# A change to a kernel

A Trainium2 kernel in raw Bass. Each change is traced through the code before it is run; then its result is given, and at the end why.

## The inputs

From the reference program:

~~~python
D_MODEL = 1024
BATCH = 1
SEQ = 512
DEPTH = 1
CHUNK = 64
QBLK = 128
N_HEADS_A = 4
HEAD_DIM_A = 64
V_DIM_A = 2 * HEAD_DIM_A
ATTN_WIDTH = N_HEADS_A * V_DIM_A
CONV_WIDTH = D_MODEL // 2
CONV_K = 31
N_REL_BUCKETS = 32
REL_MAX_DIST = 128
N_GROUPS = 8
EXPERTS_PER_GROUP = 8
N_EXPERTS = N_GROUPS * EXPERTS_PER_GROUP
TOP_K = 2
D_EXPERT = D_MODEL // 2
MOE_BLK = 128
EPS = 1e-6
Q_COLS = N_HEADS_A * 2 * HEAD_DIM_A
K_COLS = N_HEADS_A * 2 * HEAD_DIM_A
V_COLS = ATTN_WIDTH
GLU_COLS = 2 * CONV_WIDTH
GATE_COLS = 2 * D_MODEL
IN_COLS = Q_COLS + K_COLS + V_COLS + GLU_COLS + GATE_COLS
kernel_name = "hybrid_diffattn_conformer_hmoe_block"
_drawn_inputs = setup_inputs
def setup_inputs(seed: int = 0) -> dict:
    key = jax.random.key(seed)
    ks = jax.random.split(key, 26)
    def nrm(k, shape, scale):
        return jax.random.normal(k, shape, jnp.float32) * scale
    L, D = DEPTH, D_MODEL
    return {
        "x": nrm(ks[0], (BATCH, SEQ, D), 1.0),
        "w_in": nrm(ks[1], (L, D, IN_COLS), D ** -0.5),
        "lambda_q1": nrm(ks[2], (L, HEAD_DIM_A), 0.1),
        "lambda_k1": nrm(ks[3], (L, HEAD_DIM_A), 0.1),
        "lambda_q2": nrm(ks[4], (L, HEAD_DIM_A), 0.1),
        "lambda_k2": nrm(ks[5], (L, HEAD_DIM_A), 0.1),
        "g_subln": 1.0 + nrm(ks[6], (L, V_DIM_A), 0.02),
        "rel_bias": nrm(ks[7], (N_REL_BUCKETS, N_HEADS_A), 0.2),
        "w_attn_up": nrm(ks[8], (L, ATTN_WIDTH, D), ATTN_WIDTH ** -0.5),
        "w_dw": nrm(ks[9], (L, CONV_K, CONV_WIDTH), CONV_K ** -0.5),
        "b_dw": nrm(ks[10], (L, CONV_WIDTH), 0.02),
        "g_conv_ln": 1.0 + nrm(ks[11], (L, CONV_WIDTH), 0.02),
        "b_conv_ln": nrm(ks[12], (L, CONV_WIDTH), 0.02),
        "w_conv_pw2": nrm(ks[13], (L, CONV_WIDTH, D), CONV_WIDTH ** -0.5),
        "b_conv_pw2": nrm(ks[14], (L, D), 0.02),
        "w_out": nrm(ks[15], (L, D, D), D ** -0.5),
        "g_mix": 1.0 + nrm(ks[16], (L, D), 0.02),
        "g_ffn": 1.0 + nrm(ks[17], (L, D), 0.02),
        "w_router_group": nrm(ks[18], (L, D, N_GROUPS), D ** -0.5),
        "b_router_group": nrm(ks[19], (L, N_GROUPS), 0.01),
        "w_router_expert": nrm(ks[20], (L, D, N_EXPERTS), D ** -0.5),
        "b_router_expert": nrm(ks[21], (L, N_EXPERTS), 0.01),
        "w_exp_gate": nrm(ks[22], (L, N_EXPERTS, D, D_EXPERT), D ** -0.5),
        "w_exp_up": nrm(ks[23], (L, N_EXPERTS, D, D_EXPERT), D ** -0.5),
        "w_exp_down": nrm(ks[24], (L, N_EXPERTS, D_EXPERT, D), D_EXPERT ** -0.5),
        "g_final": 1.0 + nrm(ks[25], (D,), 0.02),
    }
def setup_inputs(seed=0):
    import zlib
    import numpy as np
    out = dict(_drawn_inputs(seed))
    spreads = {}
    factors = {'g_subln': 10.534,
     'g_conv_ln': 13.082,
     'b_conv_ln': 13.62,
     'b_conv_pw2': 10.194,
     'b_router_group': 25.118,
     'b_router_expert': 30.363,
     'g_final': 7.924,
     'lambda_k2': 2.728,
     'g_ffn': 5.582}
    for name, (base, spread) in spreads.items():
        noise = np.random.default_rng([zlib.crc32(name.encode()), seed]).standard_normal(out[name].shape)
        drawn = base * np.exp(spread * noise) if base else spread * noise
        out[name] = __import__('jax').numpy.asarray(drawn.astype(out[name].dtype))
    for name, factor in factors.items():
        out[name] = (out[name] * factor).astype(out[name].dtype)
    return out
~~~

## The kernel

This version passes the check below. Parts that the changes do not touch are left out, as marked.

~~~python
import math
from contextlib import ExitStack
import numpy as np
import concourse.bass as bass
from concourse import mybir
F32 = mybir.dt.float32
I32 = mybir.dt.int32
U32 = mybir.dt.uint32
F32R = mybir.dt.float32r
ALU = mybir.AluOpType
ACT = mybir.ActivationFunctionType
X = mybir.AxisListType.X
P = 128
SEQ, D = 512, 1024
T = SEQ // P
KD = D // P
# ... lines 17 to 19 left out
KC = CW // P
# ... lines 21 to 23 left out
GROUPS, EPG = 8, 8
NE = GROUPS * EPG
DE = 512
BLK = 32
NG = P // BLK
NBUF = 3
LEAD = NBUF
STATIC = 4096.0
MAXPOS = 162
# ... lines 33 to 35 left out
QCOLS = D // NG
# ... lines 37 to 53 left out
for _n, _w in [("ident", P), ("ones", P), ("pos", BLK), ("slot", 1), ("bucket", 5 * P), ("before", P), ("block", MAXPOS),
               ("flip", P), ("lane8", EPG), ("mask", P), ("turn", MAXPOS), ("class_before", NE), ("class_of", NBUF),
               ("class", 1), ("base", 1), ("expert", 1), ("blocks_min", 1), ("movable", 1), ("tie_row", NE), ("tie", 1),
               ("opposite", 1), ("pos_static", BLK)]:
# ... lines 58 to 73 left out
def constants():
# ... lines 75 to 82 left out
    put("before", p < np.arange(P)[None])
    put("ones", np.ones((P, P)))
    put("pos", np.tile(np.arange(BLK), (P, 1)))
    put("slot", p % BLK - BLK * LEAD)
# ... lines 87 to 105 left out
    put("expert", (number % GROUPS * EPG + number // GROUPS)[:, None])
    put("pos_static", np.tile(STATIC + np.arange(BLK), (P, 1)))
    put("lane8", np.tile(np.arange(EPG), (P, 1)))
# ... lines 109 to 140 left out
AT = {key: n for n, key in enumerate(PLAN)}
CHUNKS = ["glu_b", "glu_a", "q", "k", "v", "g0", "g1", "g2", "g3", "pw2", "up", "o0"]
# ... lines 143 to 145 left out
PLACE = {"glu_b": 0, "glu_a": 1, "q": 0, "k": 1, "v": 0, "g0": 1, "g1": 0, "g2": 1, "g3": 0,
# ... lines 147 to 157 left out
def conv_groups():
    done, groups = [0] * KC, []
    def take(n, upto):
        group = []
        for _ in range(n):
            c = min(range(upto), key=lambda i: done[i])
            group.append((done[c], c))
            done[c] += 1
# ... lines 166 to 171 left out
CONV_AT = {op: n for n, op in enumerate(op for group in CONV for op in group)}
def block_kernel(nc, a, out):
    def ap(name):
        return a[name]
    bias_dram = nc.dram_tensor("bias_rows", [HEADS, 5 * P], F32, kind="Internal").ap()
    with ExitStack() as ctx:
# ... lines 178 to 185 left out
        def sem(name):
            return ctx.enter_context(nc.semaphore(name))
# ... lines 188 to 201 left out
        weights = sb("weights", [P, 6 * NBUF, 4, DE])
# ... lines 203 to 217 left out
        router_w = sb("router_w", [P, (KD + 1) * (GROUPS + NE)])
        w_r = router_w[:, 0:KD * (GROUPS + NE)].rearrange("p (c n) -> p c n", c=KD)
        b_r = router_w[:, KD * (GROUPS + NE):]
        vec = sb("vec", [P, NVEC])
        taps = sb("taps", [P, KC, TAPS])
        def const(name, rows=P):
            at, w = CONST[name]
            return consts[0:rows, at:at + w]
# ... lines 226 to 267 left out
        onehot2 = working(2 * T * BLK).rearrange("p (t k s) -> p t k s", t=T, k=2)
        onehots = [working(T * BLK).rearrange("p (t s) -> p t s", t=T) for _ in range(NBUF)]
        rows_sb = working(QCOLS)
        hTb = working(QCOLS)
        gsig, act, actT = working(P), working(P), working(P)
        y_sb = [working(QCOLS) for _ in range(NBUF)]
        w_rows = [router_w[:, 0:SEQ], g_ffn[:, 0:SEQ], g_ffn[:, SEQ:2 * SEQ]]
        g_fin = weights[:, 0, 0:2, :].rearrange("p a n -> p (a n)")
# ... lines 276 to 290 left out
        def late_temp(*shape, rows=P):
            return split_view(working(math.prod(shape))[0:rows], shape)
        NR = GROUPS + NE
        logits = split_view(g_ffn[:, 0:T * NR], (T, NR))
        sel = late_temp(T, GROUPS, EPG)
        hot_e = [split_view(onehot2.rearrange("p t k s -> p (t k s)"), (T, NE)), split_view(w_rows[2][:, 0:T * NE], (T, NE))]
        hot_sum = split_view(y_sb[1], (T, NE))
        hot_c = split_view(w_rows[2][:, T * NE:2 * T * NE], (T, NE))
        own, first_b = late_temp(MAXPOS, rows=NE), late_temp(P, rows=NE)
        row_key, cmp, perm, perm_t = (late_temp(NE, rows=NE) for _ in range(4))
        order_cmp, load_hot, nblk_b = (late_temp(NE, rows=NE) for _ in range(3))
        ps_all = ps("all", [P, 8, 512])
        pair_a, ps_s, pair_b, pair_c = (ps_all[:, 2 * n:2 * n + 2, :] for n in range(4))
        bank = [pair_a[:, 0, :], pair_a[:, 1, :], pair_b[:, 0, :]]
        ps_t, ps_o, ps_oT = pair_b[:, 1, :], pair_c[:, 0, :], pair_c[:, 1, :]
        e1_inverse = ps_s[:, 0, 0:1]
        ln_rstd = ps_oT
        conv_sum = [ps_s[:, 0, :], ps_s[:, 1, :], ps_t[:, :], ps_o[:, :]]
        ps_gu, ps_actT = bank[0], bank[0][:, 2 * P:]
        ps_rows, ps_hTb = bank[1], bank[1][:, QCOLS:]
        ps_y, ps_second = ps_s[:, 0, :], ps_s[:, 1, :]
        ps_d, ps_w = pair_b, pair_c
        ps_tables, ps_ranks, ps_loads = ps_oT, ps_o, ps_t[:, 2 * P:]
        ps_add = [bank[2], ps_t, ps_o, ps_oT]
        LAST = (2, 3, 0, 1)
        pairs = [pair_a, ps_s, pair_b, pair_c]
        def rows_of(t):
            return pairs[t].rearrange("p a n -> p (a n)")
        hx_bank = [ps_t, ps_o, ps_oT, ps_s[:, 0, :], ps_s[:, 1, :], bank[2], ps_t, ps_o]
        def xT_bank(n):
            return (pair_a, pair_b)[n // 2 % 2][:, n % 2, :]
# ... lines 322 to 325 left out
        in_x = [sem(f"in_x{t}") for t in range(T)]
# ... lines 327 to 357 left out
        hot_ready, count_done, rank_done = sem("hot_ready"), sem("count_done"), sem("rank_done")
        ranks_in, ranked = sem("ranks_in"), sem("ranked")
        nblk_ready, turns_done = sem("nblk_ready"), sem("turns_done")
        first_ready, first_done = sem("first_ready"), sem("first_done")
        tables_in, tables_done = sem("tables_in"), sem("tables_done")
        xT_done, xT_ready = sem("xT_done"), sem("xT_ready")
        d_spread, d_done, w_spread, w_done, list_ready = (sem("d_spread"), sem("d_done"), sem("w_spread"), sem("w_done"),
# ... lines 365 to 370 stand in the diff
        hTb_done, hTb_ready = sem("hTb_done"), sem("hTb_ready")
        gsig_ready, act_ready = sem("gsig_ready"), sem("act_ready")
        actT_done, actT_ready = sem("actT_done"), sem("actT_ready")
        y_ready = sem("y_ready")
        listed, place_free = sem("listed"), sem("place_free")
        loop_v = sem("loop_v")
        in_gfin = sem("in_gfin")
        step_done, z_ready, z_sq, z_rms, fin_ready, out_done = sem("step_done"), sem("z_ready"), sem("z_sq"), sem("z_rms"), sem("fin_ready"), sem("out_done")
        col = [0]
        def cols(n):
# ... lines 381 to 383 left out
        ssq, rms, rstd = cols(T), cols(T), cols(T)
        lam_dot, lam_e, neg_lam, gsub = cols(2), cols(2), cols(1), cols(1)
        nmax, esum, eratio = cols(4), cols(2 * HEADS * T), cols(2)
        osq, orms, orstd, esum_rec = cols(HEADS * T), cols(HEADS * T), cols(HEADS * T), cols(HEADS * T)
        ssq2, rms2, rstd2 = cols(T), cols(T), cols(T)
        ssq3, rms3, rstd3 = cols(T), cols(T), cols(T)
        wts = cols(2 * T)
        dest = cols(2 * T)
        def small_temp(*shape, rows=P):
            return split_view(cols(math.prod(shape))[0:rows], shape)
        static_at = small_temp(T, NBUF)
        g_e, hot_g, hot_1, hot_2, le = (small_temp(T, EPG) for _ in range(5))
        gbest, code, m1, m2, d_e, gden, eden = (small_temp(T) for _ in range(7))
        ekey, rank_e, eblk, expert_r, blocks, used = (small_temp(1, rows=NE) for _ in range(6))
        unused, first_pos, turn_lo, turn_hi, rounds, own_turns = (small_temp(1, rows=NE) for _ in range(6))
        load_no, load_next, free_after = (small_temp(1, rows=NE) for _ in range(3))
        own_hot, ecmp = small_temp(NBUF, rows=NE), small_temp(SEQ // BLK, rows=NE)
        first_of, rank_of, steps_of, pos_of, slot_of = (small_temp(2 * T) for _ in range(5))
        steps = hot_c.rearrange("p t e -> p (t e)")[:, 0:2 * T * (SEQ // BLK)].rearrange("p (j n) -> p j n", j=2 * T)
        tables = consts[0:1, BUCKET:BUCKET + NTABLE].bitcast(I32)
        loads_at = tables[:, 0:MAXPOS]
# ... lines 405 to 418 left out
        def static_expert(n):
            return slice(NE - 1 - n, NE - n)
        def expert_of(n):
            o = NE - 1 - n
            return o % GROUPS * EPG + o // GROUPS
# ... lines 424 to 428 left out
        def chunk_ready(eng, name):
            before = [c for c in CHUNKS[:CHUNKS.index(name)] if PLACE[c] == PLACE[name]]
            eng.wait_ge(in_ring[PLACE[name]], 16 * (len(before) + 1))
        def tile_ready(eng, kind, m):
            eng.wait_ge(tile_done, AT[kind, m] + 1)
        def copied(kind, m):
            return bank_out[AT[kind, m] % NBANK]
        def tile_out(eng, kind, m):
            eng.wait_ge(copied(kind, m), AT[kind, m] // NBANK + 1)
        def bank_of(kind, m):
            return bank[AT[kind, m] % NBANK]
        STEPS = HEADS * T
# ... lines 441 to 447 stand in the diff
                src = {"g_mix": "g_mix", "b_pw2": "b_conv_pw2", "b_dw": "b_dw", "g_ln": "g_conv_ln",
                       "b_ln": "b_conv_ln", "g_sub": "g_subln"}[name]
# ... lines 450 to 457 stand in the diff
                if name == "up":
                    tile_ready(sp, *PIECE_TILE[-1])
                elif before:
                    tile_ready(sp, *LAST_TILE[before[-1]])
                if name in ("up", "pw2"):
                    src = ap("w_attn_up" if name == "up" else "w_conv_pw2")[0].rearrange("(c p) n -> p c n", p=P)
                    sp.dma_start(chunk(name), src).then_inc(in_ring[PLACE[name]], 16)
                else:
                    sp.dma_start(chunk(name), chunk_src[name]).then_inc(in_ring[PLACE[name]], 16)
                if name == "glu_b":
                    sp.dma_start(consts[:, P:], ap("consts")[:, P:]).then_inc(in_const2, 16)
                    for j, lam in enumerate(("lambda_q1", "lambda_k1", "lambda_q2", "lambda_k2")):
                        sp.dma_start(lam_in[:, j, :], ap(lam)[0].partition_broadcast(P)).then_inc(in_bcast, 16)
                if name == "q":
                    sp.dma_start(g_ffn[:, :], ap("g_ffn")[0].partition_broadcast(P)).then_inc(in_router, 16)
                    sp.dma_start(b_r[:, 0:GROUPS], ap("b_router_group")[0].partition_broadcast(P)).then_inc(in_router, 16)
                    sp.dma_start(b_r[:, GROUPS:], ap("b_router_expert")[0].partition_broadcast(P)).then_inc(in_router, 16)
                    sp.dma_start(w_r[:, :, 0:GROUPS],
                                 ap("w_router_group")[0].rearrange("(p c) n -> p c n", c=KD)).then_inc(in_router, 16)
                    sp.dma_start(w_r[:, :, GROUPS:],
# ... lines 478 to 481 left out
            def load_third(base, i, e):
                at = slice(base + 2 * i, base + 2 * i + 2) if isinstance(base, int) else bass.ds(base + 2 * i, 2)
                dst = weights[:, at, :, :]
                if i < 2:
                    sp.dma_start(dst.rearrange("p a c n -> p (a c n)"),
                                 (wg, wu)[i][e].rearrange("e p n -> (e p) n")).then_inc(in_w[i], 16)
                else:
                    sp.dma_start(dst.rearrange("p a c n -> p a (c n)"),
                                 wd[e].rearrange("e p h n -> (e p) h n")).then_inc(in_w[i], 16)
            def load_first(n, i):
                if n:
                    sp.wait_ge(in_w[i], 16 * n)
                load_third(6 * n, i, slice(expert_of(n), expert_of(n) + 1))
# ... lines 495 to 497 left out
            for t in range(T):
                sp.dma_start(x[:, t, :], ap("x")[0, t * P:(t + 1) * P, :]).then_inc(in_x[t], 16)
            load_first(0, 1)
            tile_ready(sp, *LAST_TILE["up"])
            load_first(0, 2)
            tile_ready(sp, "out", 2 * T - 1)
            load_first(0, 0)
            load_first(1, 1)
# ... lines 506 to 514 stand in the diff
                base = sp.value_load(base_at[0:1, bass.ds(n, 1)], min_val=0, max_val=6 * (NBUF - 1))
                free = sp.value_load(free_at[0:1, bass.ds(n, 1)], min_val=1, max_val=MAXPOS)
                return bass.ds(e, 1), base, free
            def load_gate_up(n, e, base, free):
                sp.wait_ge(in_w[0], 16 * n)
                sp.wait_ge(gu_done, free)
                sp.sem_inc(place_free, 1)
                load_third(base, 0, e)
                sp.wait_ge(in_w[1], 16 * n)
                load_third(base, 1, e)
            def load_down(n, e, base, free):
                sp.wait_ge(down_done, free)
                sp.wait_ge(in_w[2], 16 * n)
                load_third(base, 2, e)
            n_loads = sp.value_load(loads_i, min_val=NBUF + 1, max_val=NE)
# ... lines 530 to 533 left out
            last = sp.value_load(last_round, min_val=2, max_val=ROUNDS - 1)
            sp.wait_ge(gu_done, NBUF * last + 1)
            sp.dma_start(g_fin, ap("g_final").partition_broadcast(P)).then_inc(in_gfin, 16)
            for n, t in enumerate(LAST):
# ... lines 538 to 541 left out
        def _(pool):
# ... lines 543 to 555 left out
            for n in range(len(PIECES)):
# ... lines 557 to 560 left out
                if n == 3:
                    pool.wait_ge(bias_out, 16)
                    for h in range(HEADS):
                        row = bias_dram[h, 0:SEQ]
                        pool.dma_start(strip[:, h, :],
                                       bass.AP(tensor=row.tensor, offset=row.offset, ap=[[1, P], [1, SEQ]]))\
# ... lines 567 to 570 left out
            def wide_part(name, j, high, n, low):
                pool.wait_ge(high, n)
                at = slice(j * P, (j + 1) * P)
# ... lines 574 to 596 left out
        def _(act_e):
            n_link = [0]
            def link(ins):
                n_link[0] += 1
                ins.then_inc(link_s, 1)
                act_e.wait_ge(link_s, n_link[0])
# ... lines 603 to 606 left out
            for t in range(T):
                if t % 2 == 0:
                    act_e.wait_ge(in_x[t + 1], 16)
# ... lines 610 to 637 left out
            for n, (name, m) in enumerate(GLU):
# ... lines 639 to 675 left out
            def keep_o(s):
                act_e.wait_ge(o_done, s + 1)
                act_e.activation(o_raw[:, s, :], ps_o[:, 0:P], ACT.Copy).then_inc(o_copied, 1)
                if s >= 2:
                    act_e.wait_ge(o_sq, s - 1)
                act_e.activation(osq_junk[:, s % 2, :], ps_o[:, 0:P], ACT.Square,
                                 scale=VD ** -0.5, accum_out=osq[:, s:s + 1]).then_inc(o_sq, 1)
            def silu(c):
                act_e.wait_ge(ln_ready, c + 1)
                act_e.activation(conv[:, c, :], conv[:, c, :], ACT.Silu,
# ... lines 686 to 719 left out
            def wide_high_part(name, j, high):
                chunk_ready(act_e, name)
                at = slice(j * P, (j + 1) * P)
# ... lines 723 to 781 left out
            act_e.activation(g_e, g_e, ACT.Exp).then_inc(g_exp, 1)
            act_e.wait_ge(e_exp_in, 1)
            act_e.activation(d_e, d_e, ACT.Exp).then_inc(e_exp, 1)
            def copy_rows(p):
                act_e.wait_ge(rows_done, p + 1)
                act_e.activation(rows_sb, ps_rows[:, 0:QCOLS], ACT.Copy).then_inc(rows_ready, 1)
            def rows_to_block(p):
# ... lines 789 to 795 stand in the diff
                act_e.wait_ge(actT_done, p + 1)
                act_e.activation(actT, ps_actT[:, 0:P], ACT.Copy).then_inc(actT_ready, 1)
                if more:
                    rows_to_block(p + 1)
                else:
                    act_e.activation(rms3[:, 0:1], eps_col, ACT.Sqrt, bias=eps_col).then_inc(table_set, 1)
                act_e.wait_ge(down_done, p + 1)
                act_e.activation(y_sb[c], ps_y[:, 0:QCOLS], ACT.Copy).then_inc(y_ready, 1)
            copy_rows(0)
            rows_to_block(0)
            position(0, 0)
            position(1, 1)
            for done, banks, rows in ((d_done, ps_d, d_list), (w_done, ps_w, w_list)):
                for k in range(2):
                    act_e.wait_ge(done, k + 1)
                    act_e.activation(rows[:, k, :], banks[:, k, :], ACT.Copy).then_inc(list_ready, 1)
            position(2, 2)
            act_e.wait_ge(listed, 1)
            last = act_e.value_load(last_round, min_val=2, max_val=ROUNDS - 1)
            with act_e.Fori(1, last) as r:
                for c in range(NBUF):
                    position(NBUF * r + c, c)
            for c in range(NBUF):
                position(NBUF * last + c, c, more=c < NBUF - 1)
# ... lines 820 to 822 left out
            for n, t in enumerate(LAST):
# ... lines 824 to 829 left out
        def _(dve):
            n_link = [0]
            def link(ins):
                n_link[0] += 1
                ins.then_inc(link_v, 1)
                dve.wait_ge(link_v, n_link[0])
            dve.memset(small[:, 511:512], EPS).then_inc(eps_set, 1)
            def square_x(t):
                dve.wait_ge(in_x[t], 16)
# ... lines 839 to 899 left out
            def add_bias(s):
# ... lines 901 to 903 left out
                link(dve.tensor_tensor(
                    ps_s[:, :, 0:n], ps_s[:, :, 0:n],
                    strip[:, h, SEQ - n:SEQ].unsqueeze(1).to_broadcast([P, 2, n]), ALU.add))
# ... lines 907 to 988 left out
            for t in range(T):
                dve.wait_ge(in_x[t], 32)
# ... lines 991 to 1004 left out
            NR = GROUPS + NE
            dve.wait_ge(logits_done, 1)
            lg = ps_s[:, 0, 0:T * NR].rearrange("p (t n) -> p t n", n=NR)
            link(dve.tensor_tensor(logits, lg, b_r.unsqueeze(1).to_broadcast([P, T, NR]), ALU.add))
            def over(v, n):
                return v.unsqueeze(2).to_broadcast([P, v.shape[1], n])
            def first_max(values, best, code, hot):
                link(dve.tensor_reduce(best, values, X, ALU.max))
                link(dve.tensor_tensor(hot, values, over(best, EPG), ALU.is_equal))
                link(dve.scalar_tensor_tensor(out=hot, in0=hot, scalar=-float(EPG), in1=lane8, op0=ALU.mult, op1=ALU.add))
                link(dve.tensor_reduce(code, hot, X, ALU.min))
                link(dve.tensor_tensor(hot, hot, over(code, EPG), ALU.is_equal))
            lane8 = const("lane8").unsqueeze(1).to_broadcast([P, T, EPG])
            first_max(logits[:, :, 0:GROUPS], gbest, code, hot_g)
            dve.tensor_tensor(g_e, logits[:, :, 0:GROUPS], over(gbest, EPG), ALU.subtract).then_inc(g_exp_in, 1)
            group_hot = hot_g.unsqueeze(3).to_broadcast([P, T, GROUPS, EPG])
            link(dve.tensor_tensor(sel, logits[:, :, GROUPS:].rearrange("p t (g j) -> p t g j", g=GROUPS), group_hot,
                                   ALU.mult))
            link(dve.tensor_reduce(le, sel.rearrange("p t g j -> p t j g"), X, ALU.add))
            first_max(le, m1, code, hot_1)
# ... lines 1025 to 1034 stand in the diff
            numbers, ones_e = const("block", NE), const("ones", NE)
            def static_places():
                at = slice(NE - NBUF, NE)
                link(dve.scalar_tensor_tensor(out=static_at, in0=hot_sum[:, :, at], scalar=STATIC, in1=ranks[:, :, at],
                                              op0=ALU.mult, op1=ALU.add))
            def static_onehot(p):
                pos = const("pos_static").unsqueeze(1).to_broadcast([P, T, BLK])
                dve.tensor_tensor(onehots[p], over(static_at[:, :, NBUF - 1 - p], BLK), pos,
                                  ALU.is_equal).then_inc(hot_b, 1)
            def rank_experts():
# ... lines 1045 to 1050 left out
                link(dve.tensor_scalar(ecmp, numbers[:, 0:SEQ // BLK], float(BLK), ps_t[0:NE, 0:1], ALU.mult, ALU.is_lt))
# ... lines 1052 to 1081 left out
            def take_loads():
# ... lines 1083 to 1085 left out
                link(dve.tensor_scalar(loads_at, ps_loads[0:1, 0:MAXPOS], 1.0, None, ALU.max))
                dve.engine_nop().then_inc(listed, 1)
            def place_rows():
                for k in range(2):
                    link(dve.tensor_tensor(hot_c, hot_e[k], ranks, ALU.mult))
                    link(dve.tensor_reduce(rank_of.rearrange("p (t k) -> p t k", k=2)[:, :, k], hot_c, X, ALU.add))
                    link(dve.tensor_tensor(hot_c, hot_e[k],
                                           ps_tables[:, 64:64 + NE].unsqueeze(1).to_broadcast([P, T, NE]), ALU.mult))
                    link(dve.tensor_reduce(first_of.rearrange("p (t k) -> p t k", k=2)[:, :, k], hot_c, X, ALU.add))
                link(dve.tensor_scalar(slot_of, rank_of, 1.0 / BLK, None, ALU.mult))
                link(dve.tensor_tensor(steps, over(slot_of, SEQ // BLK),
                                       const("block")[:, 0:SEQ // BLK].unsqueeze(1).to_broadcast([P, 2 * T, SEQ // BLK]),
# ... lines 1098 to 1102 left out
                link(dve.scalar_tensor_tensor(out=slot_of, in0=steps_of, scalar=-float(BLK), in1=rank_of,
                                              op0=ALU.mult, op1=ALU.add))
                link(dve.scalar_tensor_tensor(out=dest, in0=pos_of, scalar=float(BLK), in1=slot_of,
                                              op0=ALU.mult, op1=ALU.add))
                dve.tensor_scalar(dest, dest, -float(BLK * LEAD), None, ALU.add).then_inc(loop_v, 1)
# ... lines 1108 to 1116 left out
            def spread(rows, values, made):
                for k in range(2):
                    one = values.rearrange("p (t k) -> p t k", k=2)[:, :, k]
                    dve.tensor_tensor(rows[:, k, :].rearrange("p (t s) -> p t s", t=T), over(one, P),
                                      ident.unsqueeze(1).to_broadcast([P, T, P]), ALU.mult).then_inc(made, 1)
            hot_k = onehot2.rearrange("p t k s -> p (t k) s")
            def next_onehot(c, p):
                dve.wait_ge(loop_v, 2 * p + 1)
                dve.wait_ge(hot_b, p + LEAD - 1)
                dve.tensor_tensor(hot_k, over(dest, BLK), pos8, ALU.is_equal).then_inc(loop_v, 1)
                dve.wait_ge(loop_v, 2 * p + 2)
                dve.tensor_tensor(onehots[c], onehot2[:, :, 0, :], onehot2[:, :, 1, :], ALU.add).then_inc(hot_b, 1)
                dve.tensor_scalar(dest, dest, -float(BLK), None, ALU.add).then_inc(loop_v, 1)
            def weigh_slots(p, c):
                dve.wait_ge(loop_w, 3 * p + 1)
                dve.wait_ge(w_ready, p + 1)
# ... lines 1133 to 1137 left out
                dve.tensor_tensor(w_rows[c], w_rows[c], ps_second, ALU.add).then_inc(w_ready, 1)
                dve.tensor_scalar(slot_at, slot_at, float(BLK), None, ALU.add).then_inc(loop_w, 1)
            def add_half(number, half, banks):
                dve.wait_ge(sums_done, number)
                for g in range(NG):
                    rows = add_rows(2 * g + half)
                    ins = dve.tensor_tensor(rows, rows, banks[g].rearrange("p (t s) -> p t s", t=T), ALU.add)
                ins.then_inc(sums_added, 1)
            def gate_and_up(p):
                dve.wait_ge(gsig_ready, p + 1)
                dve.tensor_tensor(act, gsig, ps_gu[:, P:2 * P], ALU.mult).then_inc(act_ready, 1)
            dve.wait_ge(rank_done, 1)
# ... lines 1150 to 1164 left out
            dve.sem_inc(loop_v, 2)
# ... lines 1166 to 1171 left out
            dve.sem_inc(loop_w, 1)
            dve.sem_inc(w_ready, 1)
# ... lines 1174 to 1176 left out
            dve.sem_inc(sums_added, 2)
            def add_sums(r):
                add_half(2 * r, 0, ps_add)
                add_half(2 * r + 1, 1, ps_add)
            last = dve.value_load(last_round, min_val=2, max_val=ROUNDS - 1)
            with dve.Fori(1, last) as r:
                for c in range(NBUF):
                    p = NBUF * r + c
                    gate_and_up(p)
                    next_onehot((c + 2) % NBUF, p)
# ... lines 1187 to 1199 stand in the diff
                link(dve.reciprocal(rstd3[:, t:t + 1], rms3[:, t:t + 1]))
                dve.scalar_tensor_tensor(out=x[:, t, :], in0=rows_of(t), scalar=rstd3[:, t:t + 1], in1=g_fin,
                                         op0=ALU.mult, op1=ALU.mult).then_inc(fin_ready, 1)
            dve.wait_ge(in_gfin, 16)
            for n, t in enumerate(LAST):
                final_norm(n, t)
        @block.tensor
        def _(pe):
# ... lines 1208 to 1213 left out
            def split_columns(kind, m, n):
# ... lines 1215 to 1224 left out
                for i, (w, rows) in enumerate(passes):
                    if n == 0 and i == 1:
                        pe.wait_ge(w_split, 1)
                    for c in range(KD):
# ... lines 1229 to 1232 left out
                        last = mm(dst[:, :], w[:, c, :], rows[:, c, :],
# ... lines 1234 to 1263 left out
            for n, (name, m) in enumerate(GLU):
# ... lines 1265 to 1273 left out
            for t in range(T):
                dst = open_tile("v", t)
                for i, (rows, w) in enumerate([(hT, w_high["v"]), (hT, w_low["v"]), (hT_low, w_high["v"])]):
                    for c in range(KD):
                        last = mm(dst[:, :], rows[:, c, t * P:(t + 1) * P], w[:, c, :],
# ... lines 1279 to 1300 left out
            def products(s):
# ... lines 1302 to 1305 left out
                for j in range(i + 1):
                    tile_out(pe, "v", j)
                    last = mm(ps_o[:, 0:P], aT[:, s % 2, j * P:(j + 1) * P],
                              v_sb[:, j, h * VD:(h + 1) * VD], start=j == 0, stop=j == i)
                last.then_inc(o_done, 1)
            for s in range(STEPS + 1):
# ... lines 1312 to 1316 left out
                if s == 5:
                    dst = open_tile("mean", 0)
                    for c in range(KC):
                        last = mm(dst[:, :], const("ones"), conv[:, c, :], start=c == 0, stop=c == KC - 1)
                    last.then_inc(tile_done, 1)
                if s == 8:
                    dst = open_tile("var", 0)
                    for c in range(KC):
                        pe.wait_ge(sq_ready, c + 1)
                        last = mm(dst[:, :], const("ones"), sq2[:, c % 2, :], start=c == 0, stop=c == KC - 1)
# ... lines 1327 to 1344 left out
            def split_wide(kind, m, name, j, rows_high, rows_low, high, low, n, low_rows, n_rows):
                dst = open_tile(kind, m)
                at = slice(j * P, (j + 1) * P)
# ... lines 1348 to 1365 left out
            NR = GROUPS + NE
# ... lines 1367 to 1381 left out
            def out_tile(t, half):
                dst = open_tile("out", 2 * t + half)
                rows = slice(t * P, (t + 1) * P)
                pe.wait_ge(out_w_high, 4 * half + 4)
                for c in range(KD):
                    if t + half == 0:
                        pe.wait_ge(m_high, c + 1)
                    mm(dst[:, :], gates_r[:, KD + c, rows], out_high(half, c)[:, 0, :], start=c == 0, stop=False)
                pe.wait_ge(out_w_low, 4 * half + 4)
                for c in range(KD):
                    mm(dst[:, :], gates_r[:, KD + c, rows], out_low(half)[:, c, :], start=False, stop=False)
                for c in range(KD):
                    if t + half == 0:
                        tile_out(pe, "ya", c)
                    last = mm(dst[:, :], gates_r[:, c, rows], out_high(half, c)[:, 0, :], start=False, stop=c == KD - 1)
# ... lines 1397 to 1408 left out
            ones, before = const("ones"), const("before")
            for n in range(2 * T):
                if n >= 4:
                    pe.wait_ge(xT_ready, n - 3)
                for c in range(4):
                    at = (n % 2 * 4 + c) * P
                    last = pe.transpose(xT_bank(n)[:, c * P:(c + 1) * P], x[:, n // 2, at:at + P], ident)
                last.then_inc(xT_done, 1)
            for _ in range(KEEP_BUSY):
# ... lines 1418 to 1433 stand in the diff
                    for g in range(NG):
                        last = mm(ps_rows[g * BLK:(g + 1) * BLK, 0:QCOLS], onehots[c][:, t, :],
                                  h2[:, t, g * QCOLS:(g + 1) * QCOLS], start=t == 0, stop=t == T - 1)
                last.then_inc(rows_done, 1)
            def transpose_rows(p):
                pe.wait_ge(rows_ready, p + 1)
                for c in range(2):
                    last = pe.transpose(ps_hTb[:, c * P:(c + 1) * P], rows_sb[:, c * P:(c + 1) * P], ident)
                last.then_inc(hTb_done, 1)
            def gate_up(p, c, loads):
                pe.wait_ge(hTb_ready, p + 1)
                pe.wait_ge(in_w[0], 16 * loads)
                pe.wait_ge(in_w[1], 16 * loads)
                for r in range(KD):
                    rows = hTb[:, r % 2 * P + r // 2 * BLK:r % 2 * P + (r // 2 + 1) * BLK]
                    at = 6 * c + r // 4
                    for g in range(NG):
                        cols = slice(g // 2 * 256 + g % 2, g // 2 * 256 + 256, 2)
                        last = mm(ps_gu[g * BLK:(g + 1) * BLK, 0:2 * P].rearrange("p (a n) -> p a n", a=2),
                                  rows, weights[:, at:at + 3:2, r % 4, cols], start=r == 0, stop=r == KD - 1)
                last.then_inc(gu_done, 1)
            def transpose_act(p):
                pe.wait_ge(act_ready, p + 1)
                pe.transpose(ps_actT[:, 0:P], act, ident).then_inc(actT_done, 1)
            def down(p, c, loads):
                pe.wait_ge(actT_ready, p + 1)
                pe.wait_ge(in_w[2], 16 * loads)
                for k in range(NG):
                    for g in range(NG):
                        last = mm(ps_y[g * BLK:(g + 1) * BLK, 0:QCOLS], actT[:, k * BLK:(k + 1) * BLK],
                                  weights[:, 6 * c + 4 + k // 2, k % 2 * 2 + g // 2, g % 2 * QCOLS:(g % 2 + 1) * QCOLS],
                                  start=k == 0, stop=k == NG - 1)
                last.then_inc(down_done, 1)
            def rank_rows():
# ... lines 1468 to 1470 left out
                mm(ps_tables[0:NE, 128:128 + NE], ones[0:NE, 0:NE], cmp, start=True, stop=True).then_inc(ranked, 1)
# ... lines 1472 to 1480 left out
            def load_rows():
                pe.wait_ge(tables_in, 1)
                for n, column in enumerate((expert_r, const("base", NE), free_after)):
                    mm(ps_tables[0:1, 256 + n * NE:256 + (n + 1) * NE], column, load_hot, start=True, stop=True)
                mm(ps_tables[0:1, 256 + 3 * NE:257 + 3 * NE], rounds, ident[0:NE, 0:1], start=True, stop=True)
                mm(ps_tables[0:1, 257 + 3 * NE:258 + 3 * NE], used, ones[0:NE, 0:1], start=True, stop=True)
                mm(ps_loads[0:1, 0:MAXPOS], load_next, own, start=True, stop=True).then_inc(tables_done, 1)
            def spread_rows():
                for spread, done, banks, rows in ((d_spread, d_done, ps_d, d_list), (w_spread, w_done, ps_w, w_list)):
                    for k in range(2):
                        pe.wait_ge(spread, k + 1)
                        mm(banks[:, k, :], ones, rows[:, k, :], start=True, stop=True).then_inc(done, 1)
            def sum_experts(half, banks):
                for j in range(NBUF):
                    for g in range(NG):
                        rows = slice(g * BLK, (g + 1) * BLK)
                        last = mm(banks[g], y_sb[j][rows, half * P:(half + 1) * P], w_rows[j][rows, :],
                                  start=j == 0, stop=j == NBUF - 1)
                last.then_inc(sums_done, 1)
            def sum_round(n, half, banks):
                if half == 0:
                    pe.wait_ge(y_ready, NBUF * n)
                    pe.wait_ge(w_ready, NBUF * n + 1)
                pe.wait_ge(sums_added, 2 * n + half)
                pe.sem_inc(sums_begun, 1)
                sum_experts(half, banks)
            def lead(p):
                gate_up(p, p, p + 1)
                if p == 0:
                    turns_of_classes()
                gather(p + 1, (p + 1) % NBUF)
                if p == 0:
# ... lines 1513 to 1521 stand in the diff
            rank_rows()
            transpose_rows(0)
            for p in range(LEAD):
                lead(p)
# ... lines 1526 to 1545 stand in the diff
                    position(r, c)
            def turn_back(t, halves):
                for half in halves:
                    for c in range(4 * half, 4 * half + 4):
                        mm(pairs[t][:, half, c % 4 * P:(c % 4 + 1) * P], x[:, t, c * P:(c + 1) * P], ident,
                           start=c % 4 == 0, stop=False, is_transpose=True)
            def add_rows_of(c, places, stop=False):
                for t, g in places:
                    rows = slice(g * BLK, (g + 1) * BLK)
                    done = mm(pairs[t][:, g // 2, g % 2 * QCOLS:(g % 2 + 1) * QCOLS], w_rows[c][rows, t * P:(t + 1) * P],
                              y_sb[c][rows, :], start=False, stop=stop)
                return done
# ... lines 1558 to 1590 stand in the diff
_INS = ["x", "w_in", "lambda_q1", "lambda_k1", "lambda_q2", "lambda_k2", "g_subln", "rel_bias", "w_attn_up", "w_dw",
        "b_dw", "g_conv_ln", "b_conv_ln", "w_conv_pw2", "b_conv_pw2", "w_out", "g_mix", "g_ffn", "w_router_group",
        "b_router_group", "w_router_expert", "b_router_expert", "w_exp_gate", "w_exp_up", "w_exp_down", "g_final"]
def kernel(**inputs):
    import concourse.bacc as bacc
    from concourse.bass_utils import run_bass_kernel_spmd
    nc = bacc.Bacc("TRN2", target_bir_lowering=False, num_devices=1)
    arrays, a = {}, {}
# ... lines 1599 to 1608 left out
~~~

## The check

Each version is built for the chip and then run in the instruction-level simulator with its race detector on. The run must end, and the outputs must be finite and agree with the reference within bounds. A version can fail by a data race, a semaphore race, a deadlock, NaN or inf, wrong values, a read of memory that it has not written, or a refusal by the build. The simulator fills memory that was never written with NaN and refuses most reads of bytes that still belong to an earlier tile.

## Change 1, to the kernel above

~~~diff
--- before.py
+++ after.py
@@ -365,6 +365,7 @@
                                                           sem("list_ready"))
         w_ready, loop_w = sem("w_ready"), sem("loop_w")
         sums_begun, sums_done, sums_added = sem("sums_begun"), sem("sums_done"), sem("sums_added")
+        gate_done = sem("gate_done")
         in_w = [sem(f"in_w{i}") for i in range(3)]
         gu_done, down_done = sem("gu_done"), sem("down_done")
         hot_b, rows_done, rows_ready = sem("hot_b"), sem("rows_done"), sem("rows_ready")
@@ -441,7 +442,7 @@
         block = ctx.enter_context(nc.Block())
         @block.sync
         def _(sp):
-            for t in range(2):
+            for t in range(T):
                 sp.dma_start(x[:, t, :], ap("x")[0, t * P:(t + 1) * P, :]).then_inc(in_x[t], 16)
             at = 0
             for name, rows in VEC_ROWS:
@@ -450,8 +451,6 @@
                 sp.dma_start(rows29[at:at + rows, :], ap(src)[0].rearrange("(r p) -> r p", p=P)).then_inc(in_small, 16)
                 at += rows
             sp.dma_start(taps_row, ap("w_dw")[0]).then_inc(in_small, 16)
-            for t in range(2, T):
-                sp.dma_start(x[:, t, :], ap("x")[0, t * P:(t + 1) * P, :]).then_inc(in_x[t], 16)
             sp.dma_start(rb_sb[:, :], ap("rel_bias")).then_inc(in_rb, 16)
             for n, name in enumerate(CHUNKS):
                 before = [c for c in CHUNKS[:n] if PLACE[c] == PLACE[name]]
@@ -506,9 +505,9 @@
             load_first(1, 2)
             load_first(1, 0)
             load_first(2, 1)
-            load_first(2, 2)
             sp.wait_ge(logits_done, 1)
             load_first(2, 0)
+            load_first(2, 2)
             sp.wait_ge(listed, 1)
             def load_values(n):
                 e = sp.value_load(expert_at[0:1, bass.ds(n, 1)], min_val=0, max_val=NE - 1)
@@ -789,7 +788,10 @@
                 act_e.wait_ge(hTb_done, p + 1)
                 act_e.activation(hTb, ps_hTb[:, 0:QCOLS], ACT.Copy).then_inc(hTb_ready, 1)
             def position(p, c, more=True):
-                act_e.wait_ge(gu_done, p + 1)
+                if more:
+                    act_e.wait_ge(gu_done, p + 1)
+                else:
+                    act_e.wait_ge(gate_done, 1)
                 act_e.activation(gsig, ps_gu[:, 0:P], ACT.Silu).then_inc(gsig_ready, 1)
                 if more:
                     copy_rows(p + 1)
@@ -1025,10 +1027,13 @@
             link(dve.scalar_tensor_tensor(out=le, in0=hot_1, scalar=NEG, in1=le, op0=ALU.mult, op1=ALU.add))
             first_max(le, m2, code, hot_2)
             dve.tensor_tensor(d_e, m2, m1, ALU.subtract).then_inc(e_exp_in, 1)
-            for k, hot in enumerate((hot_1, hot_2)):
-                link(dve.tensor_tensor(hot_e[k].rearrange("p t (j g) -> p t g j", g=GROUPS), group_hot,
-                                       hot.unsqueeze(2).to_broadcast([P, T, GROUPS, EPG]), ALU.mult))
-            dve.tensor_tensor(hot_sum, hot_e[0], hot_e[1], ALU.add).then_inc(hot_ready, 1)
+            def by_expert(experts, hot):
+                return dve.tensor_tensor(experts.rearrange("p t (j g) -> p t g j", g=GROUPS), group_hot,
+                                         hot.unsqueeze(2).to_broadcast([P, T, GROUPS, EPG]), ALU.mult)
+            link(dve.tensor_tensor(le, hot_1, hot_2, ALU.add))
+            by_expert(hot_sum, le).then_inc(hot_ready, 1)
+            for experts, hot in zip(hot_e, (hot_1, hot_2)):
+                link(by_expert(experts, hot))
             pos8 = const("pos").unsqueeze(1).to_broadcast([P, 2 * T, BLK])
             pos4 = const("pos").unsqueeze(1).to_broadcast([P, T, BLK])
             ranks = ps_ranks[:, 0:T * NE].rearrange("p (t e) -> p t e", t=T)
@@ -1187,13 +1192,15 @@
                     if c == 0:
                         add_sums(r)
                     weigh_slots(p, c)
+            add_half(2 * last, 0, ps_add)
             gate_and_up(NBUF * last)
             next_onehot(2, NBUF * last)
-            add_sums(last)
+            add_half(2 * last + 1, 1, ps_add)
             weigh_slots(NBUF * last, 0)
             gate_and_up(NBUF * last + 1)
             weigh_slots(NBUF * last + 1, 1)
             weigh_slots(NBUF * last + 2, 2)
+            dve.wait_ge(gu_done, NBUF * last + 3)
             gate_and_up(NBUF * last + 2)
             def final_norm(n, t):
                 dve.wait_ge(z_rms, n + 1)
@@ -1418,16 +1425,16 @@
                 mm(ps_s[:, 1, 0:2 * P], ident, consts[:, 0:2 * P], start=True, stop=True)
             pe.wait_ge(hot_ready, 1)
             pe.wait_ge(xT_ready, 2 * T)
+            mm(ps_o[:, 0:T * NE], before, hot_sum.rearrange("p t e -> p (t e)"), start=True, stop=False)
+            for u in range(T - 1):
+                last = mm(ps_o[:, (u + 1) * NE:T * NE].rearrange("p (t e) -> p t e", e=NE), ones,
+                          hot_sum[:, u:u + 1, :].to_broadcast([P, T - 1 - u, NE]), start=False, stop=u == T - 2)
+            last.then_inc(rank_done, 1)
             for t in range(T):
                 last = mm(ps_t[0:NE, 0:1], hot_sum[:, t, :], ones[:, 0:1], start=t == 0, stop=t == T - 1)
             for t in range(T):
                 last = mm(ps_t[0:NE, NE:2 * NE], ones[:, 0:NE], hot_sum[:, t, :], start=t == 0, stop=t == T - 1)
             last.then_inc(count_done, 1)
-            mm(ps_o[:, 0:T * NE], before, hot_sum.rearrange("p t e -> p (t e)"), start=True, stop=False)
-            for u in range(T - 1):
-                last = mm(ps_o[:, (u + 1) * NE:T * NE].rearrange("p (t e) -> p t e", e=NE), ones,
-                          hot_sum[:, u:u + 1, :].to_broadcast([P, T - 1 - u, NE]), start=False, stop=u == T - 2)
-            last.then_inc(rank_done, 1)
             def gather(p, c):
                 pe.wait_ge(hot_b, p + 1)
                 for t in range(T):
@@ -1513,9 +1520,9 @@
                     first_rows()
                 transpose_act(p)
                 transpose_rows(p + 1)
+                down(p, p, p + 1)
                 if p == 0:
                     load_rows()
-                down(p, p, p + 1)
                 if p == 1:
                     spread_rows()
             gather(0, 0)
@@ -1526,20 +1533,46 @@
             pe.wait_ge(listed, 1)
             pe.wait_ge(list_ready, 4)
             pe.sem_inc(sums_done, 1)
-            def position(r, c, more=True):
+            def position(r, c):
                 p = NBUF * r + c
                 loads = pe.value_load(loads_at[0:1, bass.ds(p, 1)], min_val=1, max_val=NE)
                 gate_up(p, c, loads)
                 if c == 0:
                     sum_round(r, 0, ps_add)
-                if more:
-                    gather(p + 1, (c + 1) % NBUF)
+                gather(p + 1, (c + 1) % NBUF)
                 transpose_act(p)
-                if more:
-                    transpose_rows(p + 1)
+                transpose_rows(p + 1)
                 if c == 0:
                     sum_round(r, 1, ps_add)
                 down(p, c, loads)
+            def first_of_last(p):
+                loads = pe.value_load(loads_at[0:1, bass.ds(p, 1)], min_val=1, max_val=NE)
+                gate_up(p, 0, loads)
+                sum_round(last, 1, ps_add)
+                gather(p + 1, 1)
+                transpose_act(p)
+                transpose_rows(p + 1)
+                down(p, 0, loads)
+            def position_of_last(p):
+                loads = pe.value_load(loads_at[0:1, bass.ds(p, 1)], min_val=1, max_val=NE)
+                gate_up(p, 1, loads)
+                gather(p + 1, 2)
+                transpose_act(p)
+                transpose_rows(p + 1)
+                down(p, 1, loads)
+            def end_of_last(p):
+                loads = pe.value_load(loads_at[0:1, bass.ds(p, 1)], min_val=1, max_val=NE)
+                for a in range(2):
+                    pe.wait_ge(in_w[a], 16 * loads)
+                    for r in range(KD):
+                        rows = hTb[:, r % 2 * P + r // 2 * BLK:r % 2 * P + (r // 2 + 1) * BLK]
+                        for g in range(NG):
+                            cols = slice(g // 2 * 256 + g % 2, g // 2 * 256 + 256, 2)
+                            done = mm(ps_gu[g * BLK:(g + 1) * BLK, a * P:(a + 1) * P], rows,
+                                      weights[:, 12 + r // 4 + 2 * a, r % 4, cols], start=r == 0, stop=r == KD - 1)
+                    done.then_inc((gate_done, gu_done)[a], 1)
+                transpose_act(p)
+                down(p, 2, loads)
             last = pe.value_load(last_round, min_val=2, max_val=ROUNDS - 1)
             with pe.Fori(1, last) as r:
                 for c in range(NBUF):
@@ -1558,33 +1591,42 @@
             STEP_1 = [(2, 0), (3, 1), (2, 2), (3, 3), (0, 2), (1, 3)]
             STEP_2 = [(2, 1), (3, 0), (2, 3), (3, 2), (0, 3), (1, 2)]
             LEFT_1, LEFT_2 = [(0, 0), (1, 1)], [(0, 1), (1, 0)]
-            position(last, 0)
-            position(last, 1)
+            sum_round(last, 0, ps_add)
+            first_of_last(NBUF * last)
             pe.wait_ge(sums_added, 2 * last + 2)
+            pe.sem_inc(sums_begun, 1)
+            for t in (2, 3):
+                turn_back(t, (0, 1))
+            pe.wait_ge(w_ready, NBUF * last + 2)
+            pe.wait_ge(y_ready, NBUF * last + 1)
+            add_rows_of(0, STEP_1[:4]).then_inc(step_done, 1)
+            pe.wait_ge(step_done, 1)
+            add_rows_of(0, STEP_2[:4]).then_inc(step_done, 1)
+            position_of_last(NBUF * last + 1)
             pe.wait_ge(hTb_ready, NBUF * last + 3)
             pe.wait_ge(w_ready, NBUF * last + 4)
+            for t in (0, 1):
+                turn_back(t, (1,))
             pe.wait_ge(y_ready, NBUF * last + 2)
+            pe.wait_ge(step_done, 2)
             pe.sem_inc(sums_begun, 1)
-            for t in range(T):
-                turn_back(t, (0, 1) if t >= 2 else (1,))
-            for c in range(2):
-                done = add_rows_of(c, STEP_1)
-            done.then_inc(step_done, 1)
-            pe.wait_ge(step_done, 1)
-            for c in range(2):
-                add_rows_of(c, STEP_2)
-            position(last, 2, more=False)
+            add_rows_of(0, STEP_1[4:])
+            add_rows_of(1, STEP_1).then_inc(step_done, 1)
+            pe.wait_ge(step_done, 3)
+            add_rows_of(0, STEP_2[4:])
+            add_rows_of(1, STEP_2)
+            end_of_last(NBUF * last + 2)
             turn_back(0, (0,))
             pe.wait_ge(y_ready, NBUF * last + 3)
             pe.sem_inc(sums_begun, 1)
             add_rows_of(2, STEP_2).then_inc(step_done, 1)
-            pe.wait_ge(step_done, 2)
+            pe.wait_ge(step_done, 4)
             add_rows_of(2, STEP_1, stop=True).then_inc(z_ready, 1)
             turn_back(1, (0,))
             for c in range(NBUF):
                 done = add_rows_of(c, LEFT_1)
             done.then_inc(step_done, 1)
-            pe.wait_ge(step_done, 3)
+            pe.wait_ge(step_done, 5)
             for c in range(NBUF):
                 done = add_rows_of(c, LEFT_2, stop=c == NBUF - 1)
             done.then_inc(z_ready, 1)
~~~

### Trace

1. The diff, hunk by hunk.
- New semaphore `gate_done`.
- SP loads all four `x` tiles first; the later loop for tiles 2 and 3 goes (`in_x[t]`).
- SP moves `load_first(2, 2)` behind `logits_done` and `load_first(2, 0)` (`in_w[2]`, `weights[:, 16:18]`).
- ACT waits on `gate_done` instead of `gu_done` at the last position (`ps_gu`, `gsig`).
- DVE builds `hot_sum` from `le = hot_1 + hot_2` and writes `hot_e` afterwards (`hot_ready`).
- DVE splits `add_sums(last)` into two `add_half` calls and adds a `gu_done` wait.
- PE runs the rank matmuls (`ps_o`) before the count matmuls (`ps_t`).
- PE runs `down` before `load_rows` in `lead`.
- PE gains `first_of_last`, `position_of_last` and `end_of_last`.
- The PE tail is reordered (`sums_begun`, `step_done`, `pairs`).

2. SP. Each `in_x[t]` still receives one DMA in this block, so 16 and 32 keep their meaning. `load_first(2, 2)` carries its own `sp.wait_ge(in_w[2], 32)` and is only later than before.

3. DVE routing. `le` is overwritten after `first_max(le, m2, ...)`, whose instructions are all linked; `d_e` reads only `m2` and `m1`. `hot_sum` is `group_hot * (hot_1 + hot_2)`, the same values as before. `hot_e[0]` (in `onehot2`) and `hot_e[1]` (in `w_rows[2]`) share no bytes with `hot_sum` (`y_sb[1]`). Both writes are linked before `place_rows` reads them.

4. PE swaps. `rank_done` and `count_done` each stay on the last matmul of their group, in banks 6 and 5. `down(0)` writes `ps_y` (bank 2) behind `actT_ready` and `in_w[2] >= 16`; `load_rows` writes banks 7 and 5. No wait is removed.

5. Bank numbers in `ps_all`: `pair_a` is 0 and 1, `ps_s` 2 and 3, `pair_b` 4 and 5, `pair_c` 6 and 7. `ps_gu` is bank 0, columns 0:256; `ps_actT` is bank 0, columns 256:384; `ps_rows` and `ps_hTb` are bank 1; `ps_add` is banks 4 to 7. `pairs[2]` and `pairs[3]` are banks 4 to 7.

6. Sums in the tail, with `last = 2`, p = 6, 7, 8. `sums_added` starts at 2, and round 1 lifts it to 4. `sums_done` starts at 1 and reaches 3 after round 1. `sum_round(2, 0)` needs `y_ready >= 6`, `w_ready >= 7` and `sums_added >= 4`, all products of positions up to 5; it lifts `sums_done` to 4. DVE `add_half(4, 0)` passes and gives 5. `gate_up(6)` follows, then `sum_round(2, 1)` waits for 5 before rewriting banks 4 to 7, and gives `sums_done` 5. DVE runs `gate_and_up(6)`, `next_onehot`, then `add_half(5, 1)`, giving 6. `gather(7)` needs `hot_b >= 8`, as before. No wait here depends on a later step of its own engine.

7. Early `turn_back` for t = 2, 3. `pe.wait_ge(sums_added, 6)` closes the DVE reads of banks 4 to 7 and its writes of the added rows. `add_rows_of(0, ...)` reads `w_rows[0]` after `w_ready >= 8`: 1 initial, plus positions 0 to 6. It reads `y_sb[0]` after `y_ready >= 7`. `STEP_1[:4]` uses banks 4, 6, 5, 7 for g = 0, 1, 2, 3, one row tile per bank. `step_done` counts 1, 2, 3, 4, 5 in the order of the increments, and each wait follows its increment. The Trainium skill, TensorE: Matmul & The Clock Gate, states that matmuls complete in program order, so the one increment per step suffices.

8. `turn_back(0, (1,))` writes bank 1 after `hTb_ready >= 9`, the last ACT read of that bank. `turn_back(1, (1,))` writes bank 3. It follows `w_ready >= 10`, which is incremented on the add that reads `ps_second` for position 8. `y_ready >= 8` covers `y_sb[1]`. In `STEP_1[4:]` followed by `STEP_1`, bank 1 gets g = 2 twice and bank 3 gets g = 3 twice; banks 4 to 7 follow `step_done >= 2`. `sums_begun` gains one increment over the old tail, just after `sums_added >= 6`. No printed line waits for it.

9. `end_of_last(8)`, inputs. The `hTb_ready` wait of `gate_up` is absent, but `pe.wait_ge(hTb_ready, NBUF * last + 3)` stands earlier. Index `12 + r // 4 + 2 * a` gives 12, 13 for the gate and 14, 15 for up, equal to `at:at + 3:2` with c = 2. The earlier users of bank 0 are closed: `act_ready >= 8` and `actT_ready >= 8` were awaited in `position_of_last(7)`. The a = 1 group's `start=True` clears bits only; the gate data in columns 0:128 is finished and stays.

10. Does ACT read bank 0 while PE still writes it? The a = 0 loop issues 32 matmuls into `ps_gu[g * BLK:(g + 1) * BLK, 0:128]`, and the last increments `gate_done` to 1. ACT passes `act_e.wait_ge(gate_done, 1)` and runs `activation(gsig, ps_gu[:, 0:P], ACT.Silu)`, a read of bank 0 over all 128 partitions. PE meanwhile passes only `pe.wait_ge(in_w[1], 16 * loads)`, a DMA count that ACT does not feed. It then issues 32 matmuls into `ps_gu[..., 128:256]` for g = 0 to 3, the same bank and all four quadrants. PE has no wait on `gsig_ready` before them, and ACT has no wait on `gu_done` before the Silu. The next ordering is `act_ready >= 9` in `transpose_act`, after those matmuls. The columns are disjoint, yet the Trainium skill, PSUM — Partial Sum Buffer, states that a TensorE write and a ScalarE read in one bank and quadrant collide even at disjoint columns, and that guards must go by bank and quadrant. The old code let ACT read only after `gu_done`, which covered both halves. The two accesses are unordered on every schedule: a bank conflict.

11. The DVE side of the same place. `dve.wait_ge(gu_done, 9)` precedes `gate_and_up(8)`, so the read of `ps_gu[:, P:2 * P]` follows the up matmuls, and `gsig_ready >= 9` orders it after ACT. `gu_done` reaches 9 through `(gate_done, gu_done)[1]`. `turn_back(0, (0,))` writes bank 0 after `down(8)` has waited for `actT_ready >= 9`. `turn_back(1, (0,))` writes bank 2 after `y_ready >= 9`. SP's `g_final` load into `weights[:, 0, 0:2]` waits for `gu_done >= 7`, which is still the gate-up of position 6.

12. Weighing. The counts of steps 6 to 8 close without a cycle, and the values of steps 3 and 9 match the old ones. No printed line waits for `sums_begun`, so no verdict rests on its extra increment. The fault that the printed lines show is that of step 10: the Silu read of bank 0 against the up matmuls in the same bank, with no semaphore between them. The forecast is a data race, reported as a PSUM bank conflict at the last position.

Verdict before the run: it fails with a data race (chance of passing: 30 in 100).

### Result

The version failed with a data race.

~~~text
PsumBankConflict: PSUM bank conflict (core 0): Activation READ(ps_all) and the earlier PE WRITE(ps_all) both use PSUM bank 0, partitions 0-31, and nothing orders them: the earlier instruction is PE instruction #6959 and engine Activation is only synchronized with PE instructions through #6950.
Prior Instruction I-5098 :  PE Matmult out=[dt.float32@ps_all_set+128:[[4096, 32], [1, 128]]] in=[dt.float32@sb_weights_set+29696:[[36864, 128], [2, 128]], dt.float32@sb_late_set+928:[[3700, 128], [1, 32]]] start_tensor_calc=False stop_tensor_calc=False tile_size=(128, 32) tile_position=(0, 0) 
Current Instruction I-1058 : ACT Activation wait:S[gate_done]>=1 out=[dt.float32@sb_late_set+1152:[[3700, 128], [1, 128]]] in=[dt.float32@ps_all_set:[[4096, 128], [1, 128]], 0, 1, 0] func=ActivationFunctionType.Silu  update:S[gsig_ready]++1
~~~

## Trying a fix

Step 10 found this fault. Bank 0 partitions 0-31 in the message are the g = 0 part: I-5098 writes up at `ps_all_set+128`, and I-1058 is the Silu after `gate_done`. Activation is synchronized with PE only through #6950, while the write is #6959. The repair gives up another bank.

~~~diff
--- before.py
+++ after.py
@@ -1202,5 +1202,6 @@
             weigh_slots(NBUF * last + 2, 2)
             dve.wait_ge(gu_done, NBUF * last + 3)
-            gate_and_up(NBUF * last + 2)
+            dve.wait_ge(gsig_ready, NBUF * last + 3)
+            dve.tensor_tensor(act, gsig, ps_y[:, 0:P], ALU.mult).then_inc(act_ready, 1)
             def final_norm(n, t):
                 dve.wait_ge(z_rms, n + 1)
@@ -1569,5 +1570,5 @@
                         for g in range(NG):
                             cols = slice(g // 2 * 256 + g % 2, g // 2 * 256 + 256, 2)
-                            done = mm(ps_gu[g * BLK:(g + 1) * BLK, a * P:(a + 1) * P], rows,
+                            done = mm((ps_gu, ps_y)[a][g * BLK:(g + 1) * BLK, 0:P], rows,
                                       weights[:, 12 + r // 4 + 2 * a, r % 4, cols], start=r == 0, stop=r == KD - 1)
                     done.then_inc((gate_done, gu_done)[a], 1)
~~~

Silu keeps bank 0 while the up matmuls use bank 2. The last ACT read of bank 2 is closed by `y_ready >= 8`, VectorE reads it after `gu_done >= 9`, and `down(8)` rewrites it only behind `act_ready` and `actT_ready` at 9. Banks 1 and 3 to 7 hold sums and stay untouched. No count or space changes. The remaining risk is a second fault hidden by the first, chiefly the extra `sums_begun` increment. Chance of passing: 85 in 100.

The patched version passed the check.

The run shows that the simulator finds no bank conflict any more and that the increment of `sums_begun` left open in the forecast causes no failure; the patched version was not run on a chip. The patch cures the fault: up goes to bank 2, so the Silu still needs only `gate_done` and no overlap or part of the change is given up. The other hunks passed together and are not proven one by one.

## Why change 1 failed

The rule that decides the case comes from the Trainium skill, PSUM — Partial Sum Buffer: a TensorE write and a ScalarE read in one bank and quadrant collide even at disjoint columns, so the guard goes by bank and quadrant. On a chip, an overlap would raise the collision error and can corrupt the read. Before the change, one `gu_done` increment after both halves kept the Silu behind all writes of `ps_gu` at that position.

The trace in hindsight. Step 10 decided it. The `sums_done` counts of step 6 hold on the printed lines: `pe.sem_inc(sums_done, 1)` plus the two increments of round 1 gives 3, and the two `sum_round` calls of the last round give the 4 and 5 that `add_half(4, 0)` and `add_half(5, 1)` need. Step 8 assumed that `ps_second` has no other reader in left-out lines, and left the `sums_begun` increment open. The trace named no second fault, and the run showed none.

To carry over. When one matmul group is split so that a reader can start on the first half early, check which PSUM bank and quadrants the second half writes. Disjoint columns of one bank and quadrant do not separate the accesses of two different engines, be it a TensorE write or a read or write by ScalarE or VectorE. Such a pair needs an order between the two accesses, or another bank or quadrant.
